# A change to a kernel

A Trainium2 kernel in Tile. Each change is traced through the code before it is run; then its result is given, and at the end why.

## The inputs

From the reference program:

~~~python
D_MODEL = 1024
BATCH = 1
SEQ = 256
DEPTH = 2
CTX_LEN = 256
GRID_W = 64
CONV_DIM = 512
CONV_K = 31
NA_HEADS = 8
HEAD_DIM = 64
NA_DIM = NA_HEADS * HEAD_DIM
NA_KH_MAX = 8
NA_KW = 16
ROPE_THETA = 10000.0
FFN_DIM = 2816
FFN_CONV_K = 3
N_BRANCH = 2
EPS = 1e-6
GLU_END = 2 * CONV_DIM
QKV_END = GLU_END + 3 * NA_DIM
IN_DIM = QKV_END + N_BRANCH * D_MODEL
N_MIXERS = 2
SB_HEADS = 16
SB_HEAD_DIM = D_MODEL // SB_HEADS
Q_BLOCK = 128
D_RNN = (D_MODEL * 5) // 4
LRU_BLOCKS = 10
LRU_BLOCK_W = D_RNN // LRU_BLOCKS
CONV_W = 4
LRU_C = 8.0
D_FF = ((8 * D_MODEL // 3 + 127) // 128) * 128
N_SUB = 3
MACARON_W = 0.5
N_SB_LAYERS = (DEPTH + 1) // 2
N_LRU_LAYERS = DEPTH // 2
_drawn_inputs = setup_inputs
def setup_inputs(seed=0):
    out = dict(first_inputs(seed))
    for name, value in second_inputs(seed + 1).items():
        if name != "x":
            out[name + "_2"] = value
    return out
def setup_inputs(seed=0):
    import zlib
    import numpy as np
    out = dict(_drawn_inputs(seed))
    spreads = {}
    factors = {'norm1_g': 8.0,
     'conv_dw_b': 6.096,
     'conv_ln_g': 8.0,
     'conv_ln_b': 8.0,
     'na_rpb': 8.0,
     'norm2_g': 5.443,
     'ffn_dw_b': 4.849,
     'lru_b_r_2': 7.524,
     'lru_b_i_2': 3.331,
     'final_norm_g_2': 2.803}
    for name, (base, spread) in spreads.items():
        noise = np.random.default_rng([zlib.crc32(name.encode()), seed]).standard_normal(out[name].shape)
        drawn = base * np.exp(spread * noise) if base else spread * noise
        out[name] = jnp.asarray(drawn.astype(out[name].dtype))
    for name, factor in factors.items():
        out[name] = (out[name] * factor).astype(out[name].dtype)
    return out
~~~

## The kernel

This version passes the check below. Parts that the changes do not touch are left out, as marked.

~~~python
import math
from contextlib import ExitStack
import numpy as np
import concourse.bass as bass
import concourse.tile as tile
from concourse import mybir
from concourse._compat import with_exitstack
F32 = mybir.dt.float32
F32R = mybir.dt.float32r
AF = mybir.ActivationFunctionType
ALU = mybir.AluOpType
AX = mybir.AxisListType
P = 128
D = 1024
T = 256
KD = 8
# ... lines 17 to 21 left out
RNN = 1280
KR = 10
EPS = 1e-6
NEG = -1.0e30
N_HALVES = 562
FILL_NS = 15000
# ... lines 28 to 33 stand in the diff
PA0 = 0
PV0 = 200
C_ID, C_ONE, C_R, C_U, C_TRI, C_COS, C_SIN = 0, 128, 256, 384, 512, 640, 896
NC_COLS = 1152
_VEC = [
    ("c", 8), ("c_ctx", 8), ("c_2", 8),
    ("b_ada", 96), ("mod_b", 144),
    ("norm1_g", 16), ("norm2_g", 16), ("final_norm_g", 8),
    ("norm_g_2", 48), ("final_norm_g_2", 8),
# ... lines 43 to 48 left out
for _n, _w in _VEC:
    VO[_n] = _o
    _o += _w
# ... lines 52 to 58 stand in the diff
        self.pos = 0
        self.order = []
        self.raw = {}
# ... lines 62 to 64 left out
        self.n_split = 0
        self.heads = {}
    def load_to(self, i):
        while self.n_load <= min(i, N_HALVES - 1):
            t = self.pr.tile([P, 1024], F32, tag="raw", name="raw")
            self.nc.sync.dma_start(out=t, in_=self.dram[self.n_load])
            self.raw[self.n_load] = t
            self.n_load += 1
    def head_to(self, i):
        while self.n_head <= min(i, N_HALVES - 1):
            self.load_to(self.n_head)
            h = self.ph.tile([P, 1024], F32R, tag="whi", name="whi", bufs=4)
            if self.on_dve and self.n_head % self.on_dve == 0:
                self.nc.vector.tensor_copy(h, self.raw[self.n_head])
            else:
                self.nc.scalar.copy(h, self.raw[self.n_head])
            self.heads[self.n_head] = h
# ... lines 82 to 88 stand in the diff
            self.nc.vector.tensor_tensor(l, r, h.bitcast(F32), op=ALU.subtract)
            self.hl[self.n_split] = (h, l)
            self.n_split += 1
            self.load_to(self.n_split + self.AHEAD_LOAD - 1)
# ... lines 93 to 99 stand in the diff
        self.order.append((key, r0, c0, n))
        self.pos += n
        s = slice(o * P, (o + n) * P)
        return h[:, s], l[:, s]
@with_exitstack
def two_block_kernel(ctx: ExitStack, tc: tile.TileContext, order, xT_d, ctxT_d, wst, mv0, mv, vec_d, cst_d, rpb_d, wri_d, out_d):
    nc = tc.nc
    V, S, PE, G = nc.vector, nc.scalar, nc.tensor, nc.gpsimd
    one = ctx.enter_context(tc.tile_pool(name="one", bufs=1))
    praw = ctx.enter_context(tc.tile_pool(name="praw", bufs=3))
    phl = ctx.enter_context(tc.tile_pool(name="phl", bufs=3))
    pada = ctx.enter_context(tc.tile_pool(name="pada", bufs=4))
# ... lines 112 to 114 left out
    pslot = ctx.enter_context(tc.tile_pool(name="pslot", bufs=1))
    pps = ctx.enter_context(tc.tile_pool(name="pps", bufs=5, space=bass.MemoryType.PSUM))
    cst = one.tile([P, NC_COLS], F32, name="cst")
    vec = one.tile([P, NV_COLS], F32, name="vec")
    xT = one.tile([P, KD, 2 * T], F32, name="xT")
    csil = one.tile([P, 24], F32, name="csil")
    crep = one.tile([P, 2, KD, 2, 16], F32, name="crep")
    mod = one.tile([P, 30 + 12, KD], F32, name="mod")
    eps_c = one.tile([P, 1], F32, name="eps_c")
    am = one.tile([P, 16, KD], F32, name="am")
    ident, ones = cst[:, C_ID:C_ID + P], cst[:, C_ONE:C_ONE + P]
    rmat, umat = cst[:, C_R:C_R + P], cst[:, C_U:C_U + P]
    cos_t, sin_t = cst[:, C_COS:C_COS + T], cst[:, C_SIN:C_SIN + T]
    def vcol(name, i, n=1):
        return vec[:, VO[name] + i:VO[name] + i + n]
    class Slots:
        def __init__(self, first, w, dt=F32):
            self.first, self.w, self.dt, self.t = first, w, dt, {}
# ... lines 133 to 146 left out
    def tmp(w=512, dt=F32):
        return ptmp.tile([P, 512], dt, tag="tmp", name="tmp")[:, :w]
    def psum():
        return pps.tile([P, 512], F32, tag="ps", name="ps")
    def po():
        return pps.tile([P, 512], F32, tag="po", name="po", bufs=1)
    ssq = one.tile([P, 2 * T], F32, name="ssq")
    rstd = one.tile([P, 2 * T], F32, name="rstd")
    h_hi = one.tile([P, KD, 2 * T + 2], F32R, name="h_hi")
    h_lo = one.tile([P, KD, 2 * T], F32R, name="h_lo")
    W = Weights(nc, praw, phl, wst)
# ... lines 158 to 179 left out
    def first_load(c):
        for k in range(KD):
            n = c * KD + k
            if n < 4:
                if n == 0:
                    first_tiles["wide"] = wide()
                t = first_tiles["wide"][:, 512 * n:512 * n + 512]
            elif n < 28:
                t = pslot.tile([P, 512], F32, tag=f"s{n - 4}", name=f"s{n - 4}")
            else:
                if n % 2 == 0:
                    first_tiles["ada"] = pada.tile([P, 1024], F32, tag="ada", name="ada")
                t = first_tiles["ada"][:, 512 * (n % 2):512 * (n % 2) + 512]
            nc.sync.dma_start(out=t, in_=mv0[c, k])
            first_tiles[c, k] = t
    def first_product(c):
        q = pps.tile([P, 512], F32, tag="mv", name="mv", bufs=2)
        for k in range(KD):
            r = 32 * (k % 4)
            PE.matmul(
                q[r:r + 32, :], lhsT=crep[:, 0, k].rearrange("p a b -> p (a b)"),
                rhs=first_tiles.pop((c, k)), start=k < 4, stop=k >= 4,
            )
        rows = pada.tile([P, 512], F32, tag="rows", name="rows", bufs=1)
        S.copy(rows, q)
        return rows
    def first_finish(c, rows):
        q = psum()
        for j in range(4):
            PE.transpose(q[:, j * P:j * P + P], rows[:, j * P:j * P + P], ident)
        cols = slice(2 * c, 2 * c + 2)
        b = vcol("b_ada", 0, 16).rearrange("p (s k) -> p s k", s=2)[:, :, cols]
        for v, slot in ((0, 0), (1, 30)):
            m = mod[:, slot:slot + 2, cols]
            V.tensor_reduce(
                m, q.rearrange("p (s k e x) -> p s k e x", s=2, k=2, e=4)[:, :, :, :, 16 * v], axis=AX.X, op=ALU.add
            )
            V.tensor_tensor(m, m, b, op=ALU.add)
            V.scalar_tensor_tensor(
                am[:, v, cols], m[:, 1], 1.0, vcol("norm1_g", 2 * c, 2), op0=ALU.add, op1=ALU.mult
            )
    def first_norm():
        segs = [(0, T, am[:, 0], mod[:, 0]), (T, 2 * T, am[:, 1], mod[:, 30])]
        for c in range(4):
            tiles = norm_tiles(segs, range(2 * c, 2 * c + 2))
            next(tiles)
            yield
            next(tiles)
            yield
            next(tiles, None)
# ... lines 230 to 235 stand in the diff
            t = pada.tile([P, 1024], F32, tag="ada", name="ada")
            nc.sync.dma_start(out=t, in_=mv[g - 2, k])
            for h in range(2):
                ada_loaded[ada_next[0], h] = t[:, 512 * h:512 * h + 512]
            ada_next[0] += 1
    def matvec(g, cset, jobs):
        q = pps.tile([P, 512], F32, tag="mv", name="mv", bufs=2)
        for k in range(0, KD, 2):
            n = g * KD + k
            ada_load(n + 4)
            for e in range(2):
                for h in range(2):
                    r = 64 * h + 32 * e
                    PE.matmul(
                        q[r:r + 32, :], lhsT=crep[:, cset, k + e].rearrange("p a b -> p (a b)"),
                        rhs=ada_loaded.pop((n + e, h)), start=k == 0, stop=k == KD - 2,
                    )
            ada_load(n + 6)
            yield 900
        while fin:
            finalize()
        rows = pada.tile([P, 512], F32, tag="rows", name="rows", bufs=1)
        S.copy(rows, q)
        fin.append((g, rows, jobs))
    def finalize():
        g, rows, jobs = fin.pop(0)
        q = psum()
        for j in range(4):
            PE.transpose(q[:, j * P:j * P + P], rows[:, j * P:j * P + P], ident)
        qv = q.rearrange("p (j h e x) -> p h e j x", j=4, h=2, e=2)
        for v, slot, bcol in jobs:
            m = mod[:, slot, :].rearrange("p (h j) -> p h j", h=2)
            b = vec[:, bcol:bcol + KD].rearrange("p (h j) -> p h j", h=2)
            V.tensor_tensor(m, qv[:, :, 0, :, 16 * v], b, op=ALU.add)
            V.tensor_tensor(m, qv[:, :, 1, :, 16 * v], m, op=ALU.add)
# ... lines 271 to 282 left out
    def fill(steps):
        while steps > 0 and mvq:
            try:
                if next(mvq[0]):
                    steps -= 1
            except StopIteration:
                mvq.pop(0)
    hooks = []
# ... lines 291 to 293 left out
    def after(n, fn):
        deferred.append((now[0] + n, fn))
# ... lines 296 to 299 left out
    def finish_deferred():
        while deferred:
            now[0] += 1
            run_deferred()
    def tick(pe_ns):
# ... lines 305 to 308 left out
        if hooks:
            try:
                next(hooks[0])
            except StopIteration:
                hooks.pop(0)
        since[0] += pe_ns
        if since[0] > FILL_NS:
            since[0] -= FILL_NS
            fill(1)
    def drain_hooks():
        while hooks:
            tick(0)
    def need(*slots):
        for s in slots:
# ... lines 323 to 340 stand in the diff
        V.tensor_scalar(v, q, -0.5 / width, -0.5 * EPS, op0=ALU.mult, op1=ALU.add)
        V.tensor_tensor(t, y, y, op=ALU.mult)
        V.tensor_tensor(t, t, v, op=ALU.mult)
        V.scalar_tensor_tensor(y, t, 1.5, y, op0=ALU.add, op1=ALU.mult)
    def rstd_of(t0, t1, steps=3):
        n = t1 - t0
        fill(1)
        q = psum()
        PE.matmul(q[:, :n], lhsT=ones, rhs=ssq[:, t0:t1], start=True, stop=False)
# ... lines 350 to 355 stand in the diff
        g = norm_tiles(segs)
        lazy.extend([lambda: next(g, None)] * (KD + 1))
    def norm_tiles(segs, ks=range(KD)):
        rests = []
        def rest(k, t0, t1, hp, s):
            V.scalar_tensor_tensor(
                h_lo[:, k, t0:t1], hp, s, h_hi[:, k, t0:t1].bitcast(F32), op0=ALU.add, op1=ALU.subtract
            )
        for k in ks:
            for t0, t1, a, sh in segs:
                hp = tmp(t1 - t0)
                V.scalar_tensor_tensor(
                    hp, xT[:, k, t0:t1], a[:, k:k + 1], rstd[:, t0:t1], op0=ALU.mult, op1=ALU.mult
                )
                s = sh[:, k:k + 1]
                S.activation(h_hi[:, k, t0:t1], hp, AF.Identity, bias=s)
                if len(rests) == len(segs):
                    rest(*rests.pop(0))
                rests.append((k, t0, t1, hp, s))
            if k < ks[-1]:
                yield
        yield
        for r in rests:
# ... lines 379 to 398 stand in the diff
            PE.matmul(q[:, :T], lhsT=wh, rhs=h_lo[:, k, T:], start=False, stop=False)
            PE.matmul(q[:, :T + 2], lhsT=wl, rhs=h_hi[:, k, T:], start=False, stop=k == KD - 1)
        def late(q, r):
            b = psml.tile([P, 1], F32, tag="eb", name="eb")
            V.tensor_reduce(b, q[:, T:T + 2], axis=AX.X, op=ALU.add)
            V.tensor_tensor(r, q[:, :T], rstd[:, :T], op=ALU.mult)
            return b
        part = cols[:4]
# ... lines 407 to 414 stand in the diff
                mm(q, k, c)
        er = pbig.tile([P, 4, T], F32, tag="pt", name="pt")
        todo = [(c, er[:, i], late(q, er[:, i])) for i, (c, q) in enumerate(zip(part, qs))]
        now[0] += 1
        run_deferred()
        def evacs():
            for t in todo:
                evac(*t)
                yield
        hooks.append(evacs())
        for j, c in enumerate(cols[4:n_early]):
            q = psum()
            for k in range(KD):
                mm(q, k, c)
                if k % LE == 2 and lazy:
                    lazy.pop(0)()
            tick(2600)
            r = tmp(T)
# ... lines 433 to 439 stand in the diff
        return a
    def mm3(q, wb, rh, rl, start, stop):
        wh, wl = wb
        PE.matmul(q, lhsT=wh, rhs=rh, start=start, stop=False)
        PE.matmul(q, lhsT=wh, rhs=rl, start=False, stop=False)
        PE.matmul(q, lhsT=wl, rhs=rh, start=False, stop=stop)
    def proj(key, cols, ks, rhs, n, evac, pump_ns, r0=0, group=1):
        i = 0
        while i < len(cols):
            part = cols[i:i + group]
            i += len(part)
            ns = len(part) * len(ks) * 3 * n * 0.425
            qs = [psum() for _ in part]
            for j, k in enumerate(ks):
                for _ in range(2 if j == 0 else 1):
                    if lazy:
                        lazy.pop(0)()
                for q, c in zip(qs, part):
                    rh, rl = rhs(k)
                    mm3(q[:, :n], W.block(key, r0 + k * P, c), rh, rl, j == 0, j == len(ks) - 1)
                if group > 1 and not lazy:
                    pump(pump_ns * group / len(ks))
            if group == 1:
                pump(pump_ns)
            for c, q in zip(part, qs):
                evac(c, q)
            tick(ns)
            group = 1
    def hrhs(t0, t1):
        return lambda k: (h_hi[:, k, t0:t1], h_lo[:, k, t0:t1])
    def split_out(hi, lo, src):
        S.copy(hi, src)
# ... lines 472 to 478 stand in the diff
        key = ("w_in", l)
        upad = wide()[:, :4 * ns * UW].rearrange("p (i s t) -> p i s t", s=ns, t=UW)
        cacc = Slots(0, n_tok)
        qT, kT, vt = Slots(4, 512), Slots(8, 512), Slots(12, 512)
        a_hi, a_lo = Slots(16, n_tok, F32R), Slots(20, n_tok, F32R)
        c_hi, c_lo = Slots(12, n_tok, F32R), Slots(0, n_tok, F32R)
        m_st, m_lo, m_hi = Slots(4, n_tok), Slots(4 if l == 0 else 8, n_tok, F32R), Slots(16, n_tok, F32R)
# ... lines 486 to 506 stand in the diff
                        acc = seg_view(cacc[j], ns)
                        w = vcol("conv_dw", (l * CK + t) * 4 + j)
                        src = upad[:, j, :, t:t + T]
                        if t == 0:
                            S.activation(acc, src, AF.Identity, scale=w, bias=vcol("conv_dw_b", l * 4 + j))
                        else:
                            V.scalar_tensor_tensor(acc, src, w, acc, op0=ALU.mult, op1=ALU.add)
                            yield n_tok * 1.04 + 130
# ... lines 515 to 521 stand in the diff
            PE.matmul(rp[:, :T], lhsT=rmat, rhs=dst, start=True, stop=True)
            t1 = tmp(T)
            V.tensor_tensor(t1, rp[:, :T], sin_t, op=ALU.mult)
            t2 = tmp(T)
            V.tensor_tensor(t2, dst, cos_t, op=ALU.mult)
            V.tensor_tensor(dst, t1, t2, op=ALU.add)
        def q_evac(c, q):
            i = (c - 1024) // P
            S.activation(qT[i][:, :n_tok], q[:, :n_tok], AF.Copy, scale=0.125)
            hooks.append(rope(qT[i][:, :T]))
        def k_evac(c, q):
            i = (c - 1536) // P
# ... lines 534 to 539 stand in the diff
            for k in range(KD):
                wh, wl = W.block(key, k * P, 2048 + 256 * half, 2)
                for c in range(4):
                    tk = slice(P * c, P * c + P)
                    PE.matmul(qs[c][:, :T], lhsT=h_hi[:, k, tk], rhs=wh, start=k == 0, stop=False)
                    PE.matmul(qs[c][:, :T], lhsT=h_lo[:, k, tk], rhs=wh, start=False, stop=False)
                    PE.matmul(qs[c][:, :T], lhsT=h_hi[:, k, tk], rhs=wl, start=False, stop=k == KD - 1)
# ... lines 547 to 549 left out
            for c in range(4):
                S.copy(vt[c][:, 256 * half:256 * half + 256], qs[c][:, :T])
# ... lines 552 to 556 left out
        bias = {}
        def load_bias(n):
            if n < 8:
                tag = ("s18", "s22", "s19", "s23")[n % 4]
                bias[n] = pslot.tile([P, 512], F32, tag=tag, name=tag)
                _, i, qc = units[n]
                nc.sync.dma_start(
                    out=bias[n].rearrange("p (e t) -> p e t", e=2),
                    in_=rpb_d[l, 2 * i:2 * i + 2, qc].rearrange("e p t -> p e t"),
                )
        def scores(u):
            kind, i, qc = u
            tq = T * kind + P * qc
            qs = [po() if u in units[:2] else psum(), psum()]
# ... lines 571 to 592 left out
        def scale(u):
# ... lines 594 to 638 left out
        drain_hooks()
# ... lines 640 to 662 left out
        def conv_norm():
# ... lines 664 to 685 left out
            for i in range(4):
                V.tensor_tensor(cacc[i], cacc[i], rstd[:, :n_tok], op=ALU.mult)
            for i in range(4):
                t = tmp(n_tok)
                S.activation(t, cacc[i], AF.Silu,
                             scale=vcol("conv_ln_g", l * 4 + i), bias=vcol("conv_ln_b", l * 4 + i))
                sil.append(t)
            for i in range(4):
                if i % 2 == 0:
                    yield
                split_out(c_hi[i], c_lo[i], sil[i])
        sil = []
        first, second = Slots(24, n_tok), Slots(20, n_tok)
        gt = [first[j] if l == 1 or j < 4 else second[j - 4] for j in range(8)]
        hooks.append(conv_norm())
        def cv_evac(c, q):
            j = c // P
            t = tmp(n_tok)
            V.tensor_tensor(t, q[:, :n_tok], gt[j], op=ALU.mult)
            t2 = tmp(n_tok)
            V.tensor_tensor(t2, t, m_st[j], op=ALU.add)
            split_out(m_hi[j], m_lo[j], t2)
        proj(key, [2560 + P * j for j in range(8)], range(KD), hrhs(0, n_tok), n_tok, gate_evac, 0)
        drain_hooks()
        finish_deferred()
        proj(("w_conv_out", l), [P * j for j in range(8)], range(4),
             lambda k: (c_hi[k], c_lo[k]), n_tok, cv_evac, 0)
        finish_deferred()
        need(l * 6 + 2)
        if l == 1:
            need(9, 10)
            norm_early(mod[:, 10], mod[:, 9], vcol("norm2_g", 8, 8))
        gates = [(0, T, mod[:, l * 6 + 2])]
        if l == 0:
            gates.append((T, 2 * T, mod[:, 30 + 2]))
# ... lines 721 to 726 stand in the diff
                V.scalar_tensor_tensor(
                    xT[:, j, t0:t1], q[:, t0:t1], g[:, j:j + 1], xT[:, j, t0:t1], op0=ALU.mult, op1=ALU.add
# ... lines 729 to 734 stand in the diff
        n_tok = 2 * T if l == 0 else T
        ns = n_tok // T
        pz = 1500 if l == 0 else 600
        nk = 11 if l == 0 else 22
        ring = []
        def buffer():
            if l == 0:
                return tmp(n_tok)
            if not ring:
                wd = wide()
                ring.extend(wd[:, T * i:T * i + T] for i in range(8))
                more = Slots(22, T)
                ring.extend(more[i] for i in range(4))
            ring.append(ring.pop(0))
# ... lines 749 to 751 left out
        def up_evac(c, q, bias=None):
            nonlocal u_hi, u_lo
            i = c // P
            if bias is not None:
                V.tensor_scalar(q, q, bias, None, op0=ALU.add)
            w = [vcol("ffn_dw", (l * 3 + t) * 44 + i) for t in range(3)]
            t = buffer()
            S.activation(t, q[:, :n_tok], AF.Identity, scale=w[1], bias=vcol("ffn_dw_b", l * 44 + i))
            uh, ul = u_hi, u_lo
            late = 1 if l == 1 else 0
            def taps():
                tv, qv = seg_view(t, ns), seg_view(q[:, :n_tok], ns)
                V.scalar_tensor_tensor(
                    tv[:, :, 1:], qv[:, :, :T - 1], w[0], tv[:, :, 1:], op0=ALU.mult, op1=ALU.add
                )
                V.scalar_tensor_tensor(
                    tv[:, :, :T - 1], qv[:, :, 1:], w[2], tv[:, :, :T - 1], op0=ALU.mult, op1=ALU.add
# ... lines 769 to 776 left out
            a = pend.pop(i - 22)
# ... lines 778 to 785 left out
            def split():
                split_out(uh[(i - 22) % nk], ul[(i - 22) % nk], t)
            after(1 + late, gate)
            after(2 + 2 * late, split)
        if l == 0:
            need(3, 4)
            rstd_of(0, n_tok)
            norm_split([
# ... lines 794 to 814 stand in the diff
                        xT[:, j, t0:t1], q[:, t0:t1], g[:, j:j + 1], xT[:, j, t0:t1], op0=ALU.mult, op1=ALU.add
# ... lines 816 to 828 stand in the diff
    def sub_gate(l, j, half):
        need(12 + 9 * l + 3 * j + 2)
        next_norm(l, j)
        g = am[:, 5]
        if half:
            V.tensor_scalar(g, sub_mod(l, j, 2), 1.0, 0.5, op0=ALU.add, op1=ALU.mult)
        else:
            V.tensor_scalar(g, sub_mod(l, j, 2), 1.0, None, op0=ALU.add)
        return [(0, T, g)]
    def swiglu(l, j, f):
        u_hi, u_lo = Slots(0, T, F32R), Slots(11, T, F32R)
        pend = {}
        def up_evac(c, q, bias=None):
            i = c // P
            if i < 22:
                t = tmp(T)
                S.activation(t, q[:, :T], AF.Silu, bias=0.0 if bias is None else bias)
                pend[i] = t
                return
            u = pend.pop(i - 22)
            if bias is None:
                V.tensor_tensor(u, q[:, :T], u, op=ALU.mult)
            else:
# ... lines 852 to 858 stand in the diff
             T, res, 2500)
    def stick_breaking(l, j):
        qT, kT = Slots(0, T), Slots(4, T)
        vt = Slots(8, 256)
        o_hi, o_lo = Slots(12, T, F32R), Slots(16, T, F32R)
        key = ("sb_w_qkv_2", 0)
        def q_evac(c, q, bias):
# ... lines 866 to 872 stand in the diff
        wd = wide()
        big = [pbig.tile([P, 4, T], F32, tag="pt", name="pt") for _ in range(2)]
        sps = [wd[:, 768 * e:768 * e + 768] for e in range(2)]
        sps.append(big[0][:, :3].rearrange("p a t -> p (a t)"))
        neg = wd[:, 1536:1536 + T]
        zt = [xT[:, 3 * e:3 * e + 3, T:] for e in range(2)] + [big[1][:, :3]]
        V.tensor_scalar(neg[:, :P], cst[:, C_TRI:C_TRI + P], -NEG, NEG, op0=ALU.mult, op1=ALU.add)
# ... lines 880 to 882 left out
        def stage_a(i):
            qs = [psum() for _ in range(2)]
            for q, hp in zip(qs, halves):
                PE.matmul(q[:, :T], lhsT=kT[i][hp, :P], rhs=qT[i][hp], start=True, stop=True)
            for q, hp in zip(qs, halves):
                PE.matmul(q[:, T:T + P], lhsT=kT[i][hp, P:], rhs=qT[i][hp, P:], start=True, stop=True)
            z = zt[i % 3]
            for e, q in enumerate(qs):
                V.tensor_tensor(z[:, e], q[:, :T], neg, op=ALU.add)
                V.tensor_tensor(z[:, 2, P * e:P * e + P], q[:, T:T + P], neg[:, :P], op=ALU.add)
            sp = sps[i % 3].rearrange("p (a t) -> p a t", t=T)
            S.activation(sp, z, AF.Abs)
            S.activation(sp, sp, AF.Exp, scale=-1.0)
            S.activation(sp, sp, AF.Ln, bias=1.0)
        def stage_m(i):
            sp = sps[i % 3].rearrange("p (a t) -> p a t", t=T)
            V.scalar_tensor_tensor(sp, zt[i % 3], 0.0, sp, op0=ALU.max, op1=ALU.add)
        def heads(ap):
            return ap.rearrange("p (e t) -> p e t", e=2)
        def stage_b(i):
            sp, z = sps[i % 3], zt[i % 3]
            qa, qb = psum(), psum()
            PE.matmul(qa, lhsT=umat, rhs=sp[:, :512], start=True, stop=True)
            PE.matmul(heads(qa)[:, :, P:], lhsT=ones, rhs=sp[:, 512:], start=False, stop=True, skip_group_check=True)
# ... lines 907 to 913 left out
        def stage_c(i):
# ... lines 915 to 917 left out
            for e in range(2):
                PE.matmul(o[halves[e], :T], lhsT=vt[i // 2][:, cs[e]], rhs=da[:, T * e:T * e + T], start=True, stop=True)
            for e in range(2):
                PE.matmul(o[halves[e], P:T], lhsT=vt[4 + i // 2][:, cs[e]], rhs=db[:, P * e:P * e + P],
                          start=False, stop=True, skip_group_check=True)
            split_out(o_hi[i], o_lo[i], o[:, :T])
        def v_part(part):
            qs = [psum() for _ in range(2)]
            for k in range(KD):
                wh, wl = W.block(key, k * P, 2048 + 256 * part, 2)
                for c in range(2):
                    tk = slice(P * c, P * c + P)
                    PE.matmul(qs[c][:, :T], lhsT=h_hi[:, k, tk], rhs=wh, start=k == 0, stop=False)
                    PE.matmul(qs[c][:, :T], lhsT=h_lo[:, k, tk], rhs=wh, start=False, stop=False)
                    PE.matmul(qs[c][:, :T], lhsT=h_hi[:, k, tk], rhs=wl, start=False, stop=k == KD - 1)
# ... lines 933 to 948 left out
                stage_a(n + 3)
            tick(3700)
        finish_deferred()
# ... lines 952 to 961 stand in the diff
        V.tensor_scalar(t2, e, 2.0, None, op0=ALU.add)
        V.reciprocal(t2, t2)
        V.tensor_tensor(e, e, t2, op=ALU.mult)
        V.tensor_tensor(t2, e, e, op=ALU.mult)
        V.memset(a, 1.0 / 19)
# ... lines 967 to 980 stand in the diff
        for n in range(4):
            nc.sync.dma_start(out=wri[n], in_=wri_d[:, 512 * n:512 * n + 512])
        nc.sync.dma_start(out=wd[:, :512], in_=wri_d[:, 2048:])
# ... lines 984 to 988 left out
        key = ("lru_w_in_2", 0)
        for i in range(6):
            V.memset(hxs[i][:, :3], 0.0)
        def xb_evac(c, q, bias=0.0):
            i = (c - RNN) // P
            hx = hxs[i % 6]
            S.activation(hx[:, 3:3 + T], q[:, :T], AF.Identity, bias=bias)
            x = xc[i]
            S.activation(x, hx[:, 0:T], AF.Identity, scale=vcol("lru_conv_w", i), bias=vcol("lru_conv_b", i))
            def taps():
                for tap in range(1, 4):
                    V.scalar_tensor_tensor(
                        x, hx[:, tap:tap + T], vcol("lru_conv_w", tap * KR + i), x, op0=ALU.mult, op1=ALU.add
# ... lines 1002 to 1004 left out
        def gates_of(i):
            q = psum()
            PE.matmul(q[:, :T], lhsT=wri_block(i), rhs=xc[i], start=True, stop=True)
            PE.matmul(q[:, T:], lhsT=wri_block(KR + i), rhs=xc[i], start=True, stop=True)
# ... lines 1009 to 1015 stand in the diff
            S.activation(xc[i], rg[i], AF.Exp, scale=s8[:, i:i + 1])
            S.activation(rg[i], rg[i], AF.Tanh, scale=p8[:, i:i + 1])
            t = tmp(T)
            G.tensor_tensor(t, xc[i], xc[i], op=ALU.mult)
            after(1, lambda: V.scalar_tensor_tensor(rg[i], t, 1.0, rg[i], op0=ALU.add, op1=ALU.mult))
        def scan(i):
            V.tensor_tensor(ig[i], ig[i], rg[i], op=ALU.mult)
            V.tensor_tensor_scan(ig[i], xc[i], ig[i], initial=0.0, op0=ALU.mult, op1=ALU.add)
        def output(i, src):
            t = tmp(T)
            S.activation(t, src, AF.Gelu_apprx_tanh)
            y = tmp(T)
# ... lines 1028 to 1031 left out
        def gate_evac(c, q):
# ... lines 1033 to 1038 left out
            elif i < 7:
# ... lines 1040 to 1042 left out
            elif i == 7:
                for n in range(4):
                    output(n, gt[n])
            elif i == 8:
# ... lines 1047 to 1051 left out
        W.on_dve = 2
        proj(key, [P * i for i in range(KR)], range(KD), hrhs(0, T), T, gate_evac, 0)
        W.on_dve = 0
        res = residual(sub_gate(l, j, False))
        finish_deferred()
        proj(("lru_w_out_2", 0), [P * i for i in range(KD)], range(KR), lambda k: (y_hi[k], y_lo[k]),
# ... lines 1058 to 1106 stand in the diff
            swiglu(l, 2, 1)
        rstd_of(0, T)
        for k in range(KD):
            o = tmp(T)
            V.scalar_tensor_tensor(
                o, xT[:, k, :T], vcol("final_norm_g_2", k), rstd[:, :T], op0=ALU.mult, op1=ALU.mult
            )
            nc.sync.dma_start(out=out_d[k], in_=o)
        assert W.pos == 8 * N_HALVES, W.pos
def _constants():
# ... lines 1117 to 1120 left out
    first = (i % 32) < 16
    for p in range(P):
        if first[p]:
# ... lines 1124 to 1144 left out
def kernel(**inputs):
# ... lines 1146 to 1158 left out
    vec = np.concatenate([src[n].reshape(w, P).T for n, w in _VEC], axis=1)
# ... lines 1160 to 1171 left out
    args = [nc.dram_tensor(f"in_{n}", s, F32, kind="ExternalInput").ap() for n, s in shapes.items()]
    args.append(nc.dram_tensor("out_0", (KD, P, T), F32, kind="ExternalOutput").ap())
# ... lines 1174 to 1184 left out
    for key, r0, c0, n in order[0].order:
        if key not in mats:
            mats[key] = mat(key)
        half, o = divmod(pos, 8)
# ... lines 1189 to 1195 left out
~~~

## The check

Each version is built for the chip and then run in the instruction-level simulator with its race detector on. The run must end, and the outputs must be finite and agree with the reference within bounds. A version can fail by a data race, a semaphore race, a deadlock, NaN or inf, wrong values, a read of memory that it has not written, or a refusal by the build. The simulator fills memory that was never written with NaN and refuses most reads of bytes that still belong to an earlier tile. Tile gives a tile its slot at its first write; tiles of one tag take their slots in the order in which the code first writes them, while other ready work may be reordered; a deadlock over slots is found when the kernel is built.

## Change 1, to the kernel above

~~~diff
--- before.py
+++ after.py
@@ -28,6 +28,7 @@
 LZ = 4
 LE = 4
 NE1 = 4
+NEG1 = 4
 PZ1 = 1000
 PV1 = 450
 PA1 = 0
@@ -52,7 +53,8 @@
 NV_COLS = _o
 class Weights:
     AHEAD_LOAD = 2
-    AHEAD_SPLIT = 2
+    ahead_split = 1
+    ahead_head = 0
     on_dve = 0
     def __init__(self, nc, pool_raw, pool_hl, dram):
         self.nc, self.pr, self.ph, self.dram = nc, pool_raw, pool_hl, dram
@@ -82,7 +84,7 @@
             self.n_head += 1
     def split_to(self, i):
         while self.n_split <= min(i, N_HALVES - 1):
-            self.head_to(self.n_split + 1)
+            self.head_to(self.n_split + self.ahead_head)
             r = self.raw.pop(self.n_split)
             h = self.heads.pop(self.n_split)
             l = self.ph.tile([P, 1024], F32R, tag="wlo", name="wlo")
@@ -93,7 +95,7 @@
     def block(self, key, r0, c0, n=1):
         half, o = divmod(self.pos, 8)
         assert o + n <= 8
-        self.split_to(half + self.AHEAD_SPLIT)
+        self.split_to(half + self.ahead_split)
         if o == 0:
             self.hl.pop(half - 1, None)
         h, l = self.hl[half]
@@ -230,6 +232,7 @@
             if c < 3:
                 first_finish(c + 1, first_product(c + 1))
         ada_load(2 * KD + 4)
+        W.ahead_split, W.ahead_head = 2, 1
     def ada_load(n):
         while ada_next[0] < min(n, 30 * KD):
             g, k = divmod(ada_next[0], KD)
@@ -323,18 +326,18 @@
             finish(mv_tasks[s])
             while any(f[0] <= s for f in fin):
                 finalize()
-    ss_last = [None]
-    def ss_add(k, t0, t1):
-        x = xT[:, k, t0:t1]
+    ss_last = {}
+    def ss_add(k, t0, t1, o=0, g=1.0):
+        x, acc = xT[:, k, t0:t1], ssq[:, t0 + o:t1 + o]
         if k == 0:
-            S.activation(ssq[:, t0:t1], x, AF.Square)
-        elif k == KD - 1:
-            ss_last[0] = tmp(t1 - t0)
-            S.activation(ss_last[0], x, AF.Square)
+            S.activation(acc, x, AF.Square, scale=g)
+            return
+        q = tmp(t1 - t0)
+        S.activation(q, x, AF.Square, scale=g)
+        if k == KD - 1:
+            ss_last[o] = q
         else:
-            q = tmp(t1 - t0)
-            S.activation(q, x, AF.Square)
-            V.tensor_tensor(ssq[:, t0:t1], ssq[:, t0:t1], q, op=ALU.add)
+            V.tensor_tensor(acc, acc, q, op=ALU.add)
     def rsqrt(y, q, n, width):
         S.activation(y, q, AF.Abs_reciprocal_sqrt, scale=1.0 / width, bias=eps_c)
         v, t = tmp(n), tmp(n)
@@ -350,6 +353,18 @@
         PE.matmul(q[:, :n], lhsT=ones, rhs=ss_last[0], start=False, stop=True)
         fill(steps - 1)
         rsqrt(rstd[:, t0:t1], q[:, :n], n, D)
+    def rstd_of_two():
+        fill(1)
+        q = psum()
+        both, first, t = rstd[:, :T], rstd[:, T:], tmp(T)
+        for o in (0, T):
+            PE.matmul(q[:, o:o + T], lhsT=ones, rhs=ssq[:, o:o + T], start=True, stop=False)
+            PE.matmul(q[:, o:o + T], lhsT=ones, rhs=ss_last[o], start=False, stop=True)
+        rsqrt(first, q[:, :T], T, D)
+        V.tensor_tensor(t, first, first, op=ALU.mult)
+        V.tensor_tensor(t, t, q[:, T:], op=ALU.mult)
+        rsqrt(both, t, T, D)
+        V.tensor_tensor(both, both, first, op=ALU.mult)
     lazy = []
     def norm_split(segs):
         assert not lazy
@@ -379,20 +394,22 @@
             rest(*r)
     early = []
     n_early = [0]
-    def norm_early(sc, sh, g):
+    def norm_early(sc, sh, g, g_before=None):
         slot = 4 + 2 * (n_early[0] % 2)
         n_early[0] += 1
         a = scaled(slot, sc, g)
+        if g_before is not None:
+            V.tensor_tensor(a, a, g_before, op=ALU.mult)
         hi, lo = h_hi[:, :, 2 * T], h_hi[:, :, 2 * T + 1]
         S.copy(hi, sh)
         V.tensor_tensor(lo, sh, hi.bitcast(F32), op=ALU.subtract)
-        early.append((a, sh))
+        early.append((a, sh, g_before))
     def early_tile(k):
         a = early[0][0][:, k:k + 1]
         hi = h_hi[:, k, T:2 * T]
         S.activation(hi, xT[:, k, :T], AF.Copy, scale=a)
         V.scalar_tensor_tensor(h_lo[:, k, T:2 * T], xT[:, k, :T], a, hi.bitcast(F32), op0=ALU.mult, op1=ALU.subtract)
-    def proj_early(key, cols, n, evac, pump_ns, n_early=8):
+    def proj_early(key, cols, evac, pump_ns, n_early=8, t1=T):
         def mm(q, k, c):
             wh, wl = W.block(key, k * P, c)
             PE.matmul(q[:, :T + 2], lhsT=wh, rhs=h_hi[:, k, T:], start=k == 0, stop=False)
@@ -407,8 +424,12 @@
         qs = [psum() for _ in part]
         for k in range(KD):
             if k == 2:
-                rstd_of(0, T, 0)
-                norm_split([(0, T) + early.pop()])
+                a, sh, g_before = early.pop()
+                if g_before is None:
+                    rstd_of(0, t1, 0)
+                else:
+                    rstd_of_two()
+                norm_split([(0, T, a, sh)])
             if k >= LZ and lazy:
                 lazy.pop(0)()
             for q, c in zip(qs, part):
@@ -433,7 +454,16 @@
             evac(c, r, late(q, r))
         while lazy:
             lazy.pop(0)()
+        if g_before is not None:
+            hooks.append(scale_x(g_before))
+        if t1 > T:
+            hooks.append(norm_tiles([(T, t1, scaled(1, mod[:, 37], vcol("norm1_g", 8, 8)), mod[:, 36])]))
         proj(key, cols[n_early:], range(KD), hrhs(0, T), T, evac, pump_ns)
+    def scale_x(g):
+        for k in range(KD):
+            x = xT[:, k, :T]
+            V.scalar_tensor_tensor(x, x, g[:, k:k + 1], rstd[:, T:], op0=ALU.mult, op1=ALU.mult)
+            yield
     def scaled(slot, sc, g):
         a = am[:, slot]
         V.scalar_tensor_tensor(a, sc, 1.0, g, op0=ALU.add, op1=ALU.mult)
@@ -472,7 +502,7 @@
         after(1, lambda: V.tensor_tensor(lo, src, hi.bitcast(F32), op=ALU.subtract))
     def seg_view(ap, ns):
         return ap.rearrange("p (s t) -> p s t", s=ns)
-    def mixer1(l, first_group):
+    def mixer1(l):
         n_tok = 2 * T if l == 0 else T
         ns = n_tok // T
         pz = 2500 if l == 0 else PZ1
@@ -486,21 +516,23 @@
         for z in (slice(0, CPAD), slice(CPAD + T, UW)):
             V.memset(upad[:, :, :, z], 0.0)
         pend = {}
-        glu_done = [0]
-        def glu_evac(c, q):
+        glu_done = set()
+        def glu_evac(c, q, bias=None):
             if c < 512:
+                if bias is not None:
+                    V.tensor_scalar(q, q, bias, None, op0=ALU.add)
                 pend[c] = q
                 return
             sg = tmp(n_tok)
-            S.activation(sg, q[:, :n_tok], AF.Sigmoid)
+            S.activation(sg, q[:, :n_tok], AF.Sigmoid, bias=0.0 if bias is None else bias)
             i = (c - 512) // P
             V.tensor_tensor(
                 upad[:, i, :, CPAD:CPAD + T], seg_view(pend.pop(c - 512)[:, :n_tok], ns), seg_view(sg, ns), op=ALU.mult
             )
-            glu_done[0] += 1
+            glu_done.add(i)
         def conv_task():
             for i in range(0, 4, 2):
-                while i + 2 > glu_done[0]:
+                while not glu_done >= {i, i + 1}:
                     yield 0
                 for t in range(CK):
                     for j in (i, i + 1):
@@ -515,7 +547,10 @@
         cols = [c for i in range(4) for c in (P * i, 512 + P * i)]
         conv = conv_task()
         bg.insert(0, conv)
-        proj(key, cols, range(KD), hrhs(0, n_tok), n_tok, glu_evac, pz, group=4 if first_group else 1)
+        if l == 0:
+            proj(key, cols, range(KD), hrhs(0, n_tok), n_tok, glu_evac, pz, group=4)
+        else:
+            proj_early(key, cols, glu_evac, pz, NEG1, 2 * T)
         def rope(dst):
             yield
             rp = psum()
@@ -534,6 +569,8 @@
             S.copy(kT[i], q)
             hooks.append(rope(kT[i][:, :T]))
         proj(key, [1024 + P * i for i in range(4)], range(KD), hrhs(0, n_tok), n_tok, q_evac, pz)
+        if l == 1:
+            drain_hooks()
         proj(key, [1536 + P * i for i in range(4)], range(KD), hrhs(0, 2 * T), 2 * T, k_evac, 2500)
         def v_half(half):
             qs = [psum() for _ in range(4)]
@@ -721,6 +758,7 @@
         proj(("w_out", l), [P * j for j in range(KD)], range(KD), lambda k: (m_hi[k], m_lo[k]),
              n_tok, residual(gates), pz / 2, group=4)
     def residual(gates):
+        S.preload_act_table_set("abs_reciprocal_sqrt_and_small")
         def evac(c, q):
             j = c // P
             for t0, t1, g in gates:
@@ -729,6 +767,8 @@
                 )
             ss_add(j, gates[0][0], gates[-1][1])
             if early:
+                if early[0][2] is not None:
+                    ss_add(j, 0, T, T, early[0][2][:, j:j + 1])
                 early_tile(j)
         return evac
     def conv_ffn(l):
@@ -794,21 +834,20 @@
                 (0, T, scaled(2, mod[:, 4], vcol("norm2_g", 0, 8)), mod[:, 3]),
                 (T, 2 * T, scaled(3, mod[:, 34], vcol("norm2_g", 0, 8)), mod[:, 33]),
             ])
+        if l == 0:
+            hooks.append(lambda_rates())
         need(l * 6 + 5)
         gates = [(0, T, mod[:, l * 6 + 5])]
         if l == 0:
             gates.append((T, 2 * T, mod[:, 35]))
-        res = residual(gates)
         for hf in range(22 // nk):
             u_hi, u_lo = Slots(0, n_tok, F32R), Slots(11, n_tok, F32R)
             cols = [c for i in range(nk * hf, nk * hf + nk) for c in (P * i, P * (22 + i))]
             if l == 1:
-                proj_early(("w_up", l), cols, n_tok, up_evac, pz, NE1)
+                proj_early(("w_up", l), cols, up_evac, pz, NE1)
             else:
                 proj(("w_up", l), cols, range(KD), hrhs(0, n_tok), n_tok, up_evac, pz, group=4 if hf == 0 else 1)
             def down_evac(c, q):
-                if hf == 22 // nk - 1:
-                    return res(c, q)
                 j = c // P
                 for t0, t1, g in gates:
                     V.scalar_tensor_tensor(
@@ -816,13 +855,20 @@
                     )
             drain_hooks()
             finish_deferred()
+            if hf == 22 // nk - 1:
+                if l == 0:
+                    need(6, 7)
+                    norm_early(mod[:, 7], mod[:, 6], vcol("norm1_g", 8, 8))
+                else:
+                    sub_norm(0, 0, vcol("final_norm_g", 0, 8))
+                down_evac = residual(gates)
             proj(("w_down", l), [P * j for j in range(KD)], range(nk), lambda k: (u_hi[k], u_lo[k]),
                  n_tok, down_evac, pz, r0=nk * hf * P)
     def sub_mod(l, j, what):
         return mod[:, 12 + 9 * l + 3 * j + what]
-    def sub_norm(l, j):
+    def sub_norm(l, j, g_before=None):
         need(12 + 9 * l + 3 * j, 12 + 9 * l + 3 * j + 1)
-        norm_early(sub_mod(l, j, 1), sub_mod(l, j, 0), vcol("norm_g_2", (l * 3 + j) * 8, 8))
+        norm_early(sub_mod(l, j, 1), sub_mod(l, j, 0), vcol("norm_g_2", (l * 3 + j) * 8, 8), g_before)
     def next_norm(l, j):
         if (l, j) != (1, 2):
             sub_norm(l + (j == 2), (j + 1) % 3)
@@ -852,7 +898,7 @@
                 V.scalar_tensor_tensor(u, q[:, :T], bias, u, op0=ALU.add, op1=ALU.mult)
             after(1, lambda: split_out(u_hi[i - 22], u_lo[i - 22], u))
         cols = [c for i in range(22) for c in (P * i, P * (22 + i))]
-        proj_early(("ffn_w_gu_2", l, f), cols, T, up_evac, 700)
+        proj_early(("ffn_w_gu_2", l, f), cols, up_evac, 700)
         res = residual(sub_gate(l, j, True))
         finish_deferred()
         proj(("ffn_w_down_2", l, f), [P * i for i in range(KD)], range(22), lambda k: (u_hi[k], u_lo[k]),
@@ -866,7 +912,7 @@
             V.tensor_scalar(qT[c // P], q, bias, 0.125, op0=ALU.add, op1=ALU.mult)
         def k_evac(c, q):
             S.copy(kT[(c - D) // P], q[:, :T])
-        proj_early(key, [P * i for i in range(KD)], T, q_evac, 900)
+        proj_early(key, [P * i for i in range(KD)], q_evac, 900)
         proj(key, [D + P * i for i in range(KD)], range(KD), hrhs(0, T), T, k_evac, 900)
         S.preload_act_table_set("natural_log_exp_and_others")
         ws = {}
@@ -952,10 +998,12 @@
         res = residual(sub_gate(l, j, False))
         proj(("sb_w_o_2", 0), [P * i for i in range(KD)], range(KD), lambda k: (o_hi[k], o_lo[k]),
              T, res, 900, group=4)
+    rates = []
     def lambda_rates():
         lam = vcol("lru_lambda", 0, KR)
         sc = [psml.tile([P, KR], F32, tag=f"lam{i}", name=f"lam{i}", bufs=1) for i in range(5)]
         e, t, t2, a, s8 = sc
+        rates.extend((s8, a))
         V.tensor_scalar(t, lam, -1.0, None, op0=ALU.mult)
         V.tensor_tensor(t2, lam, t, op=ALU.min)
         S.activation(e, t2, AF.Exp)
@@ -967,14 +1015,14 @@
         for c in (17, 15, 13, 11, 9, 7, 5, 3, 1):
             V.tensor_tensor(a, a, t2, op=ALU.mult)
             V.tensor_scalar(a, a, 1.0 / c, None, op0=ALU.add)
+            yield
         V.tensor_tensor(a, a, e, op=ALU.mult)
         V.tensor_scalar(a, a, 2.0, None, op0=ALU.mult)
         V.scalar_tensor_tensor(a, t, 0.0, a, op0=ALU.max, op1=ALU.add)
         V.tensor_scalar(s8, a, -8.0, None, op0=ALU.mult)
         V.tensor_scalar(a, a, 8.0, None, op0=ALU.mult)
-        p8 = a
-        return s8, p8
     def rglru(l, j):
+        s8, p8 = rates
         xc, rg, ig, gt = Slots(0, T), Slots(5, T), Slots(10, T), Slots(15, T)
         wd = wide()
         wri = Slots(20, 512)
@@ -1009,7 +1057,7 @@
             S.activation(rg[i], q[:, :T], AF.Sigmoid, bias=vcol("lru_b_r", i))
             S.activation(ig[i], q[:, T:], AF.Sigmoid, bias=vcol("lru_b_i", i))
             G.tensor_tensor(ig[i], ig[i], xc[i], op=ALU.mult)
-        proj_early(key, [RNN + P * i for i in range(KR)], T, xb_evac, 600)
+        proj_early(key, [RNN + P * i for i in range(KR)], xb_evac, 600)
         drain_hooks()
         finish_deferred()
         def decay(i):
@@ -1058,49 +1106,32 @@
              T, res, 900, group=4)
     with tc.manual_schedule():
         nc.sync.dma_start(out=vec[:, :24], in_=vec_d[:, :24])
+        for i in range(0, KD, 2):
+            for t0, x_d in ((0, xT_d), (T, ctxT_d)):
+                nc.sync.dma_start(out=xT[:, i:i + 2, t0:t0 + T], in_=x_d[:, i:i + 2])
+        nc.sync.dma_start(out=cst, in_=cst_d)
         first_load(0)
-        nc.scalar.dma_start(out=xT[:, :, :T], in_=xT_d)
-        nc.scalar.dma_start(out=xT[:, :, T:], in_=ctxT_d)
-        nc.scalar.dma_start(out=cst, in_=cst_d)
-        nc.scalar.dma_start(out=vec[:, 24:], in_=vec_d[:, 24:])
+        nc.sync.dma_start(out=vec[:, 24:], in_=vec_d[:, 24:])
+        W.load_to(1)
+        for c in range(1, 4):
+            first_load(c)
+            if c == 1:
+                W.load_to(2)
         V.memset(eps_c, EPS)
         S.activation(csil, vec[:, :24], AF.Silu)
         for i, o in ((0, 0), (1, 8)):
             V.tensor_copy(crep[:, 0, :, i, :], csil[:, o:o + KD].unsqueeze(2).to_broadcast([P, KD, 16]))
             V.tensor_copy(crep[:, 1, :, i, :], csil[:, 16:24].unsqueeze(2).to_broadcast([P, KD, 16]))
-        W.load_to(0)
-        first_load(1)
-        W.load_to(1)
-        first_load(2)
-        W.load_to(2)
-        first_load(3)
         for k in range(KD):
             ss_add(k, 0, 2 * T)
-        rows = first_product(0)
         rstd_of(0, 2 * T)
-        first_finish(0, rows)
-        s8, p8 = lambda_rates()
+        first_finish(0, first_product(0))
         mvq.extend(mv_tasks[s] for s in range(2, 30))
+        g = first_norm()
+        lazy.extend([lambda: next(g, None)] * (KD + 1))
         for l in range(2):
-            if l == 0:
-                g = first_norm()
-                lazy.extend([lambda: next(g, None)] * (KD + 1))
-            else:
-                need(6, 7)
-                n1 = vcol("norm1_g", 8, 8)
-                rstd_of(0, 2 * T)
-                norm_split([(0, T, scaled(0, mod[:, 7], n1), mod[:, 6])])
-                hooks.append(norm_tiles([(T, 2 * T, scaled(1, mod[:, 37], n1), mod[:, 36])]))
-            mixer1(l, True)
+            mixer1(l)
             conv_ffn(l)
-        rstd_of(0, T)
-        sub_norm(0, 0)
-        for k in range(KD):
-            V.scalar_tensor_tensor(
-                xT[:, k, :T], xT[:, k, :T], vcol("final_norm_g", k), rstd[:, :T], op0=ALU.mult, op1=ALU.mult
-            )
-            ss_add(k, 0, T)
-            early_tile(k)
         for l in range(2):
             swiglu(l, 0, 0)
             (stick_breaking if l == 0 else rglru)(l, 1)
~~~

### Trace

**Step 1. Hunks in order.**
- `NEG1 = 4` is added.
- Weights: `ahead_split`/`ahead_head` start at 1/0 and become 2/1 at the end of `first_norm` (tags `raw`, `whi`, `wlo`).
- `ss_add` gains an offset and a scale; `ss_last` becomes a dict (`ssq`, tag `tmp`).
- `rstd_of_two` is new: one `ps` bank, both halves of `rstd`.
- `norm_early` takes `g_before`; `proj_early` loses `n`, gains `t1`, and queues `scale_x` and context `norm_tiles` hooks.
- `mixer1(1)` enters through `proj_early`; `glu_evac` takes a bias, `glu_done` is a set, and a `drain_hooks` precedes k.
- `residual` preloads a table set and adds a second square sum.
- `conv_ffn` starts the next norm early and hooks `lambda_rates`.
- `lambda_rates` becomes a generator publishing `rates`.
- The main body reorders DMAs, now all on sync, and drops the separate norms.

**Step 2. Weight ring.** `load_to(2)` fills the three `raw` slots. Block half 0 calls `split_to(1)`: split 0 takes head 0, then `load_to(2)` is a no-op. Split 1 takes head 1, then `load_to(3)` reuses raw 0, whose readers (head 0, split 0) are already issued. Does the mid-run switch to 2/1 overflow? At half h it asks for split h+2 and head h+3: three `wlo` for 3 slots and four `whi` for 4. The slots retaken belonged to h-1, and every matmul on h-1 precedes in code. In steady state it equals the old scheme.

**Step 3. Startup.** `xT[:, i:i + 2, t0:t0 + T]` for i=0,2,4,6 and two t0 covers all 8x512 columns. `cst`, `vec[:, :24]` and `vec[:, 24:]` are complete. `first_load` uses wide (n 0-3), s0..s23 (4-27) and two `ada` tiles (28-31). `first_product(0)` comes after `crep` is written and before `upad` takes the wide slot, so the wide tile's readers are all issued. `rstd_of` calls `fill` while `mvq` is empty, so nothing runs. The lazy list has 9 entries; the generator yields 8 times, and the ninth call runs its tail. `proj` pops 2+7=9 in the first group, so c=1..3 tiles in s4..s23 are consumed before the GLU evacuations.

**Step 4. `ss_add`.** k=0 writes `acc`, k=1..6 add, k=7 goes to `ss_last[o]`. For l=0, o=0 and width 512; `rstd_of(0, 512, 0)` reads `ss_last[0]` of width 512. For the last `conv_ffn` the second call writes `ssq[:, 256:512]` and `ss_last[256]`; gates there are only (0,T), so the halves do not overlap. `rstd_of_two` reads keys 0 and T, matching.

**Step 5. `rstd_of_two`.** Does the second `start=True` in the same bank destroy the first half? The Trainium skill's PSUM page says that flag clears written bits over the bank, not data, and group one has already ended. The half survives and no later matmul adds to it. `V.tensor_tensor(t, t, q[:, T:])` has one PSUM input, which is legal. Four `qs` plus this bank make 5 of 5 `ps` slots; a `finalize` inside `fill(1)` takes and frees the fifth first.

Arithmetic: first = r1; t = r1² · sum((x·gf)²), the square sum of the normalised x; both = r2, then r1·r2. `a` is multiplied by gf, so h = x·gf·r1·r2·(1+sc)·g + sh. That is the two norms composed, epsilons included.

**Step 6. `scale_x`.** It is appended after `while lazy`, so every norm tile has read unscaled x. It reads `rstd[:, T:]` = r1. In `swiglu(0,0)` the remaining 44-8=36 columns each tick. The four early evacuations were stepped by the loop's four ticks, so one ending step and nine for `scale_x` fit. Is there a write of `rstd[:, T:]` meanwhile? None is printed before the down projection, which then sees scaled x.

**Step 7. `conv_ffn` l=0 tail.** `early_tile` writes `h_hi[:, k, 256:512]`, which the l=0 up projections read. These are all issued before the final down projection, whose operands are u slots. `need(6, 7)` precedes the use of mod 6, 7 and later 36, 37; the removed code relied on the same call before reading 37 and 36. `am` slots run 4, 6, 4, with gates in 5 and context in 1. `down_evac = residual(gates)` replaces the name only on the last half.

**Step 8. `mixer1(1)`.** Early columns are 0, 512, 128, 640 into `er` (SBUF, 4x256); `cols[4:4]` is empty. Hooks become evacs, then context norm. Remaining columns:
- 256 evacuates, tick runs evac 0.
- 768 gives {2}, tick runs 512, giving {0,2}.
- 384, tick runs 128.
- 896 gives 3, tick runs 640, completing {0,1,2,3}.

A counter would have opened channel pair 0,1 at two completions, yet only 0 and 2 exist then; `while not glu_done >= {i, i + 1}` closes that. Could `yield 0` spin in `pump`? `pump` is left out, but the passing first group pumps at j=7 with nothing done, so zero yields already occur.

**Step 9. Context tiles.** Could the k projection read h columns 256:512 still holding early tiles of x? Four q ticks cannot finish evacs' end, nine norm steps and ropes. The added `drain_hooks()` under `if l == 1` finishes them before `hrhs(0, 2 * T)`. The overwrite follows the early matmuls in code, and `rstd[:, T:]` comes from `rstd_of(0, 512, 0)`. Early operands span columns T to 2T+2, 258 wide, inside the tile and one bank.

**Step 10. Rates.** The hook is appended after the norm setup in l=0. It yields 9 times, and the ticks of the first half's up projection complete it before `drain_hooks`. `rates` is (s8, a), unpacked as s8, p8 in `rglru`, with `a` scaled by 8 last. Tags `lam0..4` are each used once.

**Step 11. Remaining.** The `ptmp` depth is left out; the new holders include a second `ss_last` tile and three in `rstd_of_two`, all with forward readers. The set name `abs_reciprocal_sqrt_and_small` is not among the Trainium skill's named sets; the skill does not say whether it exists. The call form is that of `natural_log_exp_and_others`. The second square takes a [P,1] scale, legal for ScalarE. All `proj_early` callers drop the width argument.

**Step 12. Weighing.** No printed line gives a fault. The riskiest access is the k projection's read of context columns, closed by `drain_hooks()`; next is the GLU order, closed by the set test. The residual doubt lies in the set name and hidden pool depths. The forecast is a pass.

Verdict before the run: it passes the check (chance of passing: 85 in 100).

### Result

The version passed the check.

## Why change 1 passed

A near version read memory that it had not written, or went out of bounds:

~~~text
RuntimeError: Attempt to read data for sbuf tensor wide_6194 (id: 939) accessed memory that's potentially conflicting with
  - wide_2513 (line 148, id: 425)
~~~

From that version to this one:

~~~diff
--- before.py
+++ after.py
@@ -517,5 +517,5 @@
             V.memset(upad[:, :, :, z], 0.0)
         pend = {}
-        glu_done = [0]
+        glu_done = set()
         def glu_evac(c, q, bias=None):
             if c < 512:
@@ -530,8 +530,8 @@
                 upad[:, i, :, CPAD:CPAD + T], seg_view(pend.pop(c - 512)[:, :n_tok], ns), seg_view(sg, ns), op=ALU.mult
             )
-            glu_done[0] += 1
+            glu_done.add(i)
         def conv_task():
             for i in range(0, 4, 2):
-                while i + 2 > glu_done[0]:
+                while not glu_done >= {i, i + 1}:
                     yield 0
                 for t in range(CK):
~~~

The weak spot is the first group of `mixer1(1)`. `proj_early` holds back the evacuations of columns 0, 512, 128 and 640 and runs one per `tick`, while later columns are evacuated at once. Column 768 completes `upad` row 2, and the next tick's column 512 completes row 0. Row 1 is written only when column 640 is evacuated, in the tick after 896.

A counter reads 2 after rows 2 and 0, so `while i + 2 > glu_done[0]` lets the conv task start on rows 0 and 1. The next pumps then read `src = upad[:, j, :, t:t + T]` for j = 1 before the GLU product has written it. `while not glu_done >= {i, i + 1}`, fed by `glu_done.add(i)`, waits for the rows themselves.

The near version differs only in those lines. Its message reports a read of `wide_6194` in bytes that still belong to `wide_2513`. `upad` is taken from `wide()`, so the tile is likely the layer-1 `upad`, with row 1 still holding an earlier wide tile. The rule comes from the check: most reads of bytes that still belong to an earlier tile are refused. The row order comes from the code.

On a chip. No chip run of this version is shown, and a pass in the simulator leaves that open.

The trace in hindsight. The forecast was right. Step 8 decided it: it ran the ticks, found rows 2 and 0 complete first, and named the set test as the line that closes the hazard, which is what the near run shows. Step 12 ranked this second, behind the context-column read closed by `drain_hooks()`; no run shows that one failing.

Step 11's "three in `rstd_of_two`" is neither the number in use together, which is at most two, nor the number requested. The function requests one `tmp` itself and `rsqrt` takes two in each of two calls, so five are requested in all.

The result settles the two doubts that rested on unprinted facts: the builder accepts the set name `abs_reciprocal_sqrt_and_small`, and the pool depth suffices. The `pump` doubt in step 8, whose body is left out, is settled too.

To carry over. When a change defers some producers of a buffer behind others, run the completion order by hand and check that each consumer waits for the rows it reads, not for a count of completed rows.
